# A change to a kernel

A Trainium2 kernel in raw Bass. Each change is traced through the code before it is run; then its result is given, and at the end why.

## The inputs

From the reference program:

~~~python
D_MODEL = 1024
BATCH = 1
SEQ = 512
DEPTH = 2
DEC_BATCH = 8
DEC_SEQ = 1
PAST_LEN = 4096
PAGE_SIZE = 128
N_META = 16
N_MIXERS = 2
N_RET_LAYERS = (DEPTH + 1) // 2
N_CONV_LAYERS = DEPTH // 2
RET_HEADS = 4
RET_DK = D_MODEL // RET_HEADS
RET_DV = 2 * RET_DK
RET_VDIM = RET_HEADS * RET_DV
RET_IN = 2 * D_MODEL + 2 * RET_VDIM
RET_CHUNK = 128
ROPE_BASE = 10000.0
CONV_DIM = D_MODEL
CONV_WIDTH = 3
D_FF = 2816
FFN_CONV_WIDTH = 3
NORM_EPS = 1e-6
GN_EPS = 1e-6
kernel_name = "retnet_shortconv_convffn_decoder_step"
_drawn_inputs = setup_inputs
def setup_inputs(seed: int = 0) -> dict:
    key = jax.random.key(seed)
    ks = jax.random.split(key, 20)
    nrm = jax.random.normal
    f32 = jnp.float32
    return {
        "x_prompt": nrm(ks[0], (BATCH, SEQ, D_MODEL), f32),
        "x_sample": nrm(ks[1], (DEC_BATCH, DEC_SEQ, D_MODEL), f32),
        "state_ret": 0.05 * nrm(ks[2], (N_RET_LAYERS, DEC_BATCH, RET_HEADS, RET_DK, RET_DV), f32),
        "state_conv": nrm(ks[3], (N_CONV_LAYERS, DEC_BATCH, CONV_WIDTH - 1, CONV_DIM), f32),
        "state_ffn": nrm(ks[4], (DEPTH, DEC_BATCH, FFN_CONV_WIDTH - 1, D_FF), f32),
        "meta_tokens": nrm(ks[5], (N_META, D_MODEL), f32),
        "norm_mix": 1.0 + 0.05 * nrm(ks[6], (DEPTH, D_MODEL), f32),
        "norm_ffn": 1.0 + 0.05 * nrm(ks[7], (DEPTH, D_MODEL), f32),
        "norm_final": 1.0 + 0.05 * nrm(ks[8], (D_MODEL,), f32),
        "w_ret_in": nrm(ks[9], (N_RET_LAYERS, D_MODEL, RET_IN), f32) * D_MODEL ** -0.5,
        "w_ret_out": nrm(ks[10], (N_RET_LAYERS, RET_VDIM, D_MODEL), f32) * RET_VDIM ** -0.5,
        "w_sc_in": nrm(ks[11], (N_CONV_LAYERS, D_MODEL, 3 * CONV_DIM), f32) * D_MODEL ** -0.5,
        "w_sc_conv": nrm(ks[12], (N_CONV_LAYERS, CONV_WIDTH, CONV_DIM), f32) * CONV_WIDTH ** -0.5,
        "w_sc_out": nrm(ks[13], (N_CONV_LAYERS, CONV_DIM, D_MODEL), f32) * CONV_DIM ** -0.5,
        "w_ffn_in": nrm(ks[14], (DEPTH, D_MODEL, 2 * D_FF), f32) * D_MODEL ** -0.5,
        "w_ffn_conv": nrm(ks[15], (DEPTH, FFN_CONV_WIDTH, D_FF), f32) * FFN_CONV_WIDTH ** -0.5,
        "b_ffn_conv": 0.02 * nrm(ks[16], (DEPTH, D_FF), f32),
        "w_ffn_out": nrm(ks[17], (DEPTH, D_FF, D_MODEL), f32) * D_FF ** -0.5,
    }
def setup_inputs(seed=0):
    import zlib
    import numpy as np
    out = dict(_drawn_inputs(seed))
    spreads = {}
    factors = {'b_ffn_conv': 3.849}
    for name, (base, spread) in spreads.items():
        noise = np.random.default_rng([zlib.crc32(name.encode()), seed]).standard_normal(out[name].shape)
        drawn = base * np.exp(spread * noise) if base else spread * noise
        out[name] = __import__('jax').numpy.asarray(drawn.astype(out[name].dtype))
    for name, factor in factors.items():
        out[name] = (out[name] * factor).astype(out[name].dtype)
    return out
~~~

## The kernel

This version passes the check below. Parts that the changes do not touch are left out, as marked.

~~~python
from contextlib import ExitStack
import numpy as np
import concourse.bass as bass
from concourse import mybir
F32 = mybir.dt.float32
F32R = mybir.dt.float32r
ACT = mybir.ActivationFunctionType
ALU = mybir.AluOpType
P = 128
D = 1024
KD = D // P
N_META, SEQ, NB = 16, 512, 8
TP = N_META + SEQ
T = TP + NB
HEADS, DK, DV = 4, 256, 512
VDIM = HEADS * DV
DFF = 2816
JF = DFF // P
PAST = 4096
EPS = 1e-6
BLK = [(128 * j, min(128, TP - 128 * j)) for j in range(5)]
PCOL = [0, 536, 936, 1208, 1352]
PTOT = 1376
CUT = 256
TILE = 32
C_RET = 8
N_RET = T - C_RET
N_SC = T - 12
UNIT = 1024
NR, NS = 2, 4
U_HEAD = 16
U_FFN_IN = [HEADS * U_HEAD, HEADS * U_HEAD + 44 + 22 + 24 + 8]
U_FFN_OUT = [u + 44 for u in U_FFN_IN]
U_SC_IN = U_FFN_OUT[0] + 22
U_SC_OUT = U_SC_IN + 24
U_ALL = U_FFN_OUT[1] + 22
X_SETUP = 0
PAIR_A, PAIR_B = (1, 2), (0, 3)
PAIRS = (PAIR_A, PAIR_B)
INNER = (1, 2, 3, 1)
DOWN = PAIR_A + PAIR_B
XW_RET = X_SETUP + 8 * HEADS
XW_FFN = [XW_RET + 8, XW_RET + 24]
XW_SC = XW_RET + 16
N_CONST = 7
PR_ZERO = N_CONST + 2
K_LAG = 2
Z_AT = (2, 4, 7, 8)
SEED = 3
FF_CONV, FF_BIAS, FF_ROWS = 32, 38, 40
D_MIX, D_FFN, D_FINAL, D_CONV, D_STATE, D_ROWS = 0, 2, 4, 5, 8, 24
def build(nc, io):
    ctx = ExitStack()
    def sem(name):
        return ctx.enter_context(nc.semaphore(name))
    def sb(name, shape, dt=F32, scope=ctx):
        return scope.enter_context(nc.sbuf_tensor(name, shape, dt))
    with ctx:
        X = sb("x_res", [P, KD, T])
        with ExitStack() as s0:
            YT = sb("y_t", [P, KD, 520], scope=s0)
        HH = sb("h_hi", [P, KD * T + P], F32R)
        HL = sb("h_lo", [P, KD * T + P], F32R)
        RAW = sb("w_raw", [P, NR, UNIT])
        WH = sb("w_hi", [P, NS, UNIT], F32R)
        WL = sb("w_lo", [P, NS, UNIT], F32R)
        TMP = sb("tmp", [P, 5, T])
        R = sb("rms", [P, T])
        RN = sb("rms_rows", [P, 5])
        CF = sb("ffn_consts", [P, JF, FF_ROWS])
        CD = sb("model_consts", [P, KD, D_ROWS])
        GF = [sb(f"ffn_last{l}", [P, 10, JF]) for l in range(2)]
        GC = sb("conv_last", [P, 10, KD])
        IDENT = sb("ident", [P, P])
        MEAN_D = sb("mean_d", [P, P])
        MEAN_V = sb("mean_v", [P, P])
        EPST = sb("eps", [P, 1])
        SEEDT = sb("seed", [P, 8])
        SEL = sb("row_sum", [P, NB])
        KV = TMP[:].rearrange("p a n -> p (a n)")[:, 2 * T:2 * T + 2 * DV]
        PS = ctx.enter_context(nc.psum_tensor("ps", [P, 8, 512], F32))
        VSCR = nc.dram_tensor("v_scratch", (NB, DV), F32, kind="Internal").ap()
        with ExitStack() as s1:
            SQ = sb("x_squares", [P, KD, T], scope=s1)
        with ExitStack() as s2:
            with ExitStack() as s3:
                VB = sb("v_bcast", [P, NB, DV], scope=s3)
            ZRH = sb("ret_z_hi", [P, 4, N_RET], F32R, scope=s2)
            ZRL = sb("ret_z_lo", [P, 4, N_RET], F32R, scope=s2)
            S = sb("states", [P, NB, 2 * DV], scope=s2)
            O = sb("q_k_or_out", [P, 4, T], scope=s2)
            Q, K = O[:, 0:2, :], O[:, 2:4, :]
            V = sb("v_rows", [P, 5, DV], scope=s2)
            KN = sb("k_rows", [P, 5, DK], scope=s2)
            G = sb("gate", [P, 4 * N_RET], scope=s2)
            PR = sb("scores", [P, PTOT], scope=s2)
            OS = sb("dec_out_rows", [P, DV], scope=s2)
            QG = sb("dec_q", [P, 2, NB], scope=s2)
            QM = sb("dec_q_spread", [P, 2, 96], scope=s2)
            KD8 = sb("dec_k", [P, 2, NB], scope=s2)
            DEC = sb("decay", [P, TP + 6 + 24], scope=s2)
            COS = sb("cos_r", [P, T], scope=s2)
            SIN = sb("sin_r", [P, T], scope=s2)
        with ExitStack() as s4:
            ZH = sb("z_hi", [P, JF, N_SC], F32R, scope=s4)
            ZL = sb("z_lo", [P, JF, N_SC], F32R, scope=s4)
        with ExitStack() as s5:
            YN = sb("y_rows", [P, 5, D], scope=s5)
# ... lines 109 to 114 left out
        v_sent, kv_sent, copied, sent = (
            sem("v_sent"), sem("kv_sent"), sem("copied"), sem("sent"))
        vb_in = [sem(f"vb_in{half}") for half in range(2)]
        head_stored, rows_seen = sem("head_stored"), sem("rows_seen")
        const_ready = sem("const_ready")
        unit_done = sem("unit_done")
        first_q_done = sem("first_q_done")
        half_in, half_hi, half_lo = sem("first_half_in"), sem("first_half_hi"), sem("first_half_lo")
        qk_scaled = sem("qk_scaled")
        stat_done, rows_stat = sem("stat_done"), sem("rows_stat")
        score_done, knat_done, kv_done = sem("score_done"), sem("knat_done"), sem("kv_done")
        inner_done, samp_done, ot_done = sem("inner_done"), sem("samp_done"), sem("ot_done")
        gstat_done, gate2_done = sem("gstat_done"), sem("gate2_done")
        y_t = sem("y_t_done")
        down_done = sem("down_done")
        hi_ready = sem("hi_ready")
        h_hi, h_sq, rstd, rows_rstd = sem("h_hi_ready"), sem("h_sq"), sem("rstd"), sem("rows_rstd")
        v_ready, kn_ready, kv_ready = sem("v_ready"), sem("kn_ready"), sem("kv_ready")
        samp_kv, o_ready, os_ready = sem("samp_kv"), sem("o_ready"), sem("os_ready")
# ... lines 134 to 138 left out
        h_lo, ss_sum, r_ready, rn_ready = sem("h_lo_ready"), sem("ss_sum"), sem("r_ready"), sem("rn_ready")
        rope, qm_ready, p_ready, s_upd = sem("rope"), sem("qm_ready"), sem("p_ready"), sem("s_upd")
# ... lines 141 to 148 left out
        def spans(w):
            w0 = w + (-w) % 4
            at = 0 if w0 == w else 512 - w0
            return ((0, at, w0), (1, 0, 2 * w - w0))
        def halves(ap, a=2):
            if a == 2 and spans(ap.shape[-1] // 2)[0][1]:
                return ap
            return ap.rearrange("p (a n) -> p a n", a=a)
        def slot(s, w):
            at = spans(w)[0][1]
            if at:
                return PS[:].rearrange("p b n -> p (b n)")[:, 1024 * s + at:1024 * s + at + 2 * w]
            return PS[:, 2 * s:2 * s + 2, 0:w]
        def h_cols(t, k, c, n):
            return t[:, k * T + c:k * T + c + n]
        w_all = io["w_units"]
        block = ctx.enter_context(nc.Block())
        @block.gpsimd
        def _(pool):
            pool.memset(IDENT[:], 0.0).then_inc(const_ready, 1)
            pool.memset(MEAN_D[:], 1.0 / D).then_inc(const_ready, 1)
            pool.memset(MEAN_V[:], 1.0 / DV).then_inc(const_ready, 1)
            pool.memset(EPST[:], EPS).then_inc(const_ready, 1)
            pool.memset(HH[:, KD * T:].bitcast(F32), 0.0).then_inc(const_ready, 1)
            pool.memset(HL[:, KD * T:].bitcast(F32), 0.0).then_inc(const_ready, 1)
            pool.wait_ge(const_ready, 1)
            pool.affine_select(out=IDENT[:], in_=IDENT[:], compare_op=ALU.not_equal, fill=1.0, base=0,
                               pattern=[[-1, P]], channel_multiplier=1).then_inc(const_ready, 1)
            pool.memset(SEEDT[:, 0:1], 0.0).then_inc(unit_done, NS)
            pool.memset(SEEDT[:, 1:2], 0.0).then_inc(hi_ready, NR)
            pool.memset(SEEDT[:, 2:3], 0.0).then_inc(lo_ready, NR)
            pool.memset(SEEDT[:, 3:4], 0.0).then_inc(up_read, SEED)
            pool.memset(SEEDT[:, 4:5], 0.0).then_inc(sc_read, SEED)
            pool.memset(QM[:], 0.0).then_inc(const_ready, 1)
            pool.memset(PR[:, TP:T], 0.0).then_inc(const_ready, 1)
        @block.sync
        def _(sp):
            def load(c, m=0, i=0):
                need = m * i + (c + 1)
                sp.wait_ge(hi_ready, need)
                sp.wait_ge(lo_ready, need)
                if c == U_SC_IN + 4:
                    sp.sem_inc(head_stored, 1)
                src = w_all[bass.ds(m * i + c, 1)].rearrange("o p n -> (o p) n")
                sp.dma_start(RAW[:, c % NR, :], src).then_inc(raw_in[c % NR], 16)
            def in_heads(h, n):
                load(n, U_HEAD, h)
            def x_tile(k):
                sp.dma_start(X[:, k, :], io["x_all"][:, k, :]).then_inc(x_in[k], 16)
            st_in = io["state_ret"][0].rearrange("b h (i e) v -> b h i (e v)", e=2)
            st_out = io["ret_s"][0].rearrange("b h (i e) v -> b h i (e v)", e=2)
            kv_dst = io["ret_p"][0, 0].rearrange("h (i e) v -> h i (e v)", e=2)
            sp.dma_start(RAW[:, 0, 0:512], w_all[0, :, 0:512]).then_inc(half_in, 16)
            x_tile(0)
            sp.dma_start(CD[:], io["model_consts"]).then_inc(const_in, 16)
            sp.dma_start(RAW[:, 0, 512:], w_all[0, :, 512:]).then_inc(raw_in[0], 16)
            x_tile(1)
            in_heads(0, 1)
# ... lines 207 to 216 left out
            def head(h, first):
                for n in range(4 if first else 0, 6):
                    in_heads(h, n)
                if first:
                    sp.wait_ge(ss_sum, 7)
                else:
                    sp.wait_ge(s_upd, NB * h)
                sp.dma_start(DEC[:], io["decay"][h]).then_inc(dec_in, 16)
                for b in range(NB):
                    if not first:
                        sp.wait_ge(s_out[b], 16 * h)
                    sp.dma_start(S[:, b, :], st_in[b, h]).then_inc(s_in[b], 16)
                    if b == 3:
                        in_heads(h, 6)
                for n in range(7, 14):
                    in_heads(h, n)
                sp.wait_ge(v_ready, 3 * h + 1)
                sp.dma_start(VSCR, V[16:24, 4, :]).then_inc(v_sent, 16)
                sp.wait_ge(v_sent, 16 * h + 16)
                for half in range(2):
                    b = half * NB // 2
                    sp.dma_start(VB[:, b:b + NB // 2, :], VSCR[b:b + NB // 2, :].partition_broadcast(P)).then_inc(vb_in[half], 16)
                sp.wait_ge(kv_ready, h + 1)
                sp.dma_start(kv_dst[h], KV).then_inc(kv_sent, 16)
                for b in range(NB):
                    sp.wait_ge(s_upd, NB * h + (b + 1))
                    sp.dma_start(st_out[b, h], S[:, b, :]).then_inc(s_out[b], 16)
                for n in range(14, 16):
                    in_heads(h, n)
# ... lines 246 to 250 left out
            def ffn_units(l):
                with sp.Fori(0, JF // 2) as i:
                    for n in range(4):
                        load(U_FFN_IN[l] + n, 4, i)
                for n in range(22):
                    load(U_FFN_OUT[l] + n)
                    if n == 4:
                        sp.wait_ge(gf_kept, JF * (l + 1))
                        sp.dma_start(io["ffn_last"][l], GF[l][:].rearrange("p t j -> p (t j)")).then_inc(sent, 16)
# ... lines 260 to 277 left out
        def _(pe):
            mm = pe.matmul
            def three(s, w, lhs, xh, xl, first, last):
                wh, wl = lhs
                for n, (a, b) in enumerate(((wh, xh), (wh, xl), (wl, xh))):
                    lo = 0
                    for half, at, n_col in spans(w):
                        out = mm(PS[:, 2 * s + half, at:at + n_col], a, b[:, lo:lo + n_col],
                                 start=first and n == 0, stop=last and n == 2)
                        lo += n_col
                return out
            def unit_ready(c, m=0, i=0):
                pe.wait_ge(lo_ready, m * i + (NR + c + 1))
            def lhs_pair(c, kk, e):
                lo = kk * 256 + e * P
                return WH[:, c % NS, lo:lo + P], WL[:, c % NS, lo:lo + P]
            def pair_of_k(c0, slots, c, w, m=0, i=0, h_ready=None, between=None):
                for half in range(2):
                    unit_ready(c + half, m, i)
                    for kk in range(4):
                        k = 4 * half + kk
                        if h_ready is not None:
                            pe.wait_ge(h_lo, h_ready + k + 1)
                        for e in range(2):
                            out = three(slots[e], w, lhs_pair(c + half, kk, e),
                                        h_cols(HH, k, c0, 2 * w), h_cols(HL, k, c0, 2 * w), k == 0, k == KD - 1)
                        if k == 4 and between is not None:
                            between()
                    out.then_inc(unit_done, 1)
            def statistic(s, ones, src, w):
                lo = 0
                for half, at, n_col in spans(w):
                    out = mm(PS[:, 2 * s + half, at:at + n_col], ones[:], src[:, lo:lo + n_col], start=True, stop=True)
                    lo += n_col
                return out
            def norm_statistic(norm, x_all, n):
                pe.wait_ge(ss_sum, 7 * (norm + 1))
                pe.wait_ge(x_written, x_all)
                statistic(3, MEAN_D, TMP[:, 2, 0:n], n // 2).then_inc(stat_done, 1)
            def first_qk():
                pe.wait_ge(const_ready, N_CONST)
                def part(c, slot_no, k, e):
                    return three(slot_no, T // 2, lhs_pair(c, k % 4, e), h_cols(HH, k, 0, T), h_cols(HL, k, 0, T),
                                 k == 0, k == KD - 1)
# ... lines 322 to 341 left out
                    part(2 * (k // 4) + 1, PAIR_B[0], k, 0)
                for k in range(KD):
                    out = part(2 * (k // 4) + 1, PAIR_B[1], k, 1)
                    if k == 3:
                        out.then_inc(unit_done, 2)
                out.then_inc(unit_done, 1)
                pe.wait_ge(ss_sum, 7)
                pe.wait_ge(rope, 4)
                statistic(1, MEAN_D, TMP[:, 2, :], T // 2).then_inc(stat_done, 1)
                for b in range(5):
                    n = min(P, T - b * P)
                    out = mm(PS[0:n, 3, 300 + b:301 + b], TMP[:, 2, b * P:b * P + n], MEAN_D[:, 0:1], start=True, stop=True)
                out.then_inc(rows_stat, 1)
            def head(h, first, last):
                if first:
                    first_qk()
                else:
                    pe.wait_ge(x_written, 8 * h + (X_SETUP - 2))
                    pair_of_k(0, PAIR_A, 0, T // 2, U_HEAD, h)
                    pe.wait_ge(x_written, 8 * h + X_SETUP)
                    pair_of_k(0, PAIR_B, 2, T // 2, U_HEAD, h)
                banks = [2, 3, 4, 5, 0]
                pe.wait_ge(rope, 12 * h + 4)
                for n in range(4, 8):
                    unit_ready(n, U_HEAD, h)
                    for b in ((2, 3, 4, 0, 1) if first else range(5)):
                        if n == 4 and b == 4:
                            pe.wait_ge(rope, 12 * h + 10)
                        if first and n == 4 and b == 0:
                            pe.wait_ge(rstd, 1)
                            pe.wait_ge(rows_rstd, 2)
                        for kk in range(2):
                            k = 2 * (n - 4) + kk
                            xh, xl = h_cols(HH, k, b * P, P), h_cols(HL, k, b * P, P)
                            wh = WH[:, n % NS, kk * DV:(kk + 1) * DV]
                            wl = WL[:, n % NS, kk * DV:(kk + 1) * DV]
                            for q, (a, c) in enumerate(((xh, wh), (xl, wh), (xh, wl))):
                                out = mm(PS[:, banks[b], :], a, c, start=k == 0 and q == 0, stop=k == KD - 1 and q == 2)
                    out.then_inc(unit_done, 1)
                pe.wait_ge(rope, 12 * h + 12)
                if first:
                    pe.wait_ge(qk_scaled, 4)
                for j, (m0, mn) in enumerate(BLK):
                    for e in range(2):
                        at = (j % 2) * DK + e * P
                        out = pe.transpose(PS[0:mn, (6, 6, 7, 7, 1)[j], at:at + P], K[:, e, m0:m0 + mn], IDENT[:])
                    if j in (3, 4):
                        out.then_inc(knat_done, 1)
                where = [None, (4, 0), (5, 0), (0, 0), (0, 144)]
                for j, (m0, mn) in enumerate(BLK):
                    if j == 0:
                        pe.wait_ge(v_some, 2 * h + 1)
                        pe.wait_ge(v_ready, 3 * h + 2)
                    if j == 1:
                        pe.wait_ge(v_some, 2 * h + 2)
                        pe.wait_ge(v_ready, 3 * h + 3)
                    for e in range(2):
                        if j == 0:
# ... lines 400 to 403 left out
                            bank, at = where[j]
                            if j == 4:
                                mn, m1 = 24, T
                            else:
                                m1 = TP
                            out = mm(PS[0:mn, bank, at:at + m1 - m0], K[:, e, m0:m0 + mn], Q[:, e, m0:m1], start=e == 0, stop=e == 1)
                    if j in (0, 2, 4):
                        out.then_inc(score_done, 1)
                pe.wait_ge(kn_ready, 5 * h + 5)
                for e in range(2):
                    for j, (m0, mn) in enumerate(BLK):
                        out = mm(PS[:, 6 + e, :], KN[0:mn, j, e * P:(e + 1) * P], V[0:mn, j, :], start=j == 0, stop=j == 4)
                out.then_inc(kv_done, 1)
                pe.wait_ge(qm_ready, 3 * h + 3)
                for b0 in (0, 4):
                    for c in range(4):
                        pe.wait_ge(s_in[b0 + c], 16 * h + 16)
                    for e in range(2):
                        for c in range(4):
# ... lines 423 to 426 left out
                pe.wait_ge(p_ready, 5 * h + 5)
                pe.wait_ge(const_ready, PR_ZERO)
                for dt in range(4):
                    if dt == 2:
# ... lines 431 to 450 left out
                row.then_inc(ot_done, 1)
                def gate_part(u, slots, kk, e):
                    k = 4 * (u % 2) + kk
                    return three(slots[e], N_RET // 2, lhs_pair(u, kk, e), h_cols(HH, k, C_RET, N_RET),
                                 h_cols(HL, k, C_RET, N_RET), k == 0, k == KD - 1)
# ... lines 456 to 487 left out
                for p, kks in ((0, (0, 1)), (1, (0, 1)), (0, (2, 3)), (1, (2, 3)), (2, (0, 1, 2, 3)), (3, (0, 1, 2, 3))):
# ... lines 489 to 495 left out
                    for kk in kks:
                        if p == 0:
                            pe.wait_ge(z_lo, 4 * h + (kk + 1))
                        for e in range(2):
                            out = three(slots[e], N_RET // 2, lhs_pair(12 + p, kk, e), ZRH[:, kk, :], ZRL[:, kk, :], kk == 0, kk == 3)
# ... lines 501 to 509 left out
                def body(i, first):
                    if first:
                        pe.wait_ge(x_written, x_all - 2)
                        pair_of_k(c0, PAIR_A, u0, w, h_ready=8 * norm, between=lambda: norm_statistic(norm, x_all, n_in))
                        pe.wait_ge(rstd, norm + 1)
                    else:
                        pe.wait_ge(up_read, 2 * i + (JF * l + SEED))
                        pair_of_k(c0, PAIR_A, u0, w, 4, i)
                        pe.wait_ge(gate_read, 2 * i + JF * l)
                    pair_of_k(c0, PAIR_B, u0 + 2, w, 4, i)
# ... lines 520 to 583 left out
            def y_rows(bank, b, half):
                n = P if b < 4 else NB
                for k in range(4 * half, 4 * half + 4):
                    if b == 0:
                        pe.wait_ge(y_ready, k + 1)
                    out = pe.transpose(PS[0:n, bank, (k % 4) * P:(k % 4 + 1) * P], YT[:, k, b * P:b * P + n], IDENT[:])
                out.then_inc(y_t, 1)
# ... lines 591 to 600 left out
            out.then_inc(rows_stat, 1)
            pe.wait_ge(rows_rstd, 4)
            y_rows(7, 3, 1)
            pe.wait_ge(y_out, 2)
# ... lines 605 to 607 left out
        def _(act):
            fn = act.activation
            def split_hi(c, m=0, i=0):
                act.wait_ge(unit_done, m * i + (c + 1))
                rounds = c // NR + 1
                act.wait_ge(raw_in[c % NR], (16 * m // NR) * i + 16 * rounds)
                fn(WH[:, c % NS, :], RAW[:, c % NR, :], ACT.Copy).then_inc(hi_ready, 1)
            def norm_tile(k, norm, c, n, g):
                if g is not None:
                    fn(h_cols(HH, k, c, n), X[:, k, c:c + n], ACT.Copy, scale=CD[:, k, g:g + 1]).then_inc(h_hi, 1)
                else:
                    fn(YT[:, k, :], X[:, k, c:c + n], ACT.Copy, scale=CD[:, k, D_FINAL:D_FINAL + 1]).then_inc(y_ready, 1)
                if k >= 2:
                    act.wait_ge(ss_sum, 7 * norm + k - 1)
                fn(TMP[:, k % 2, 0:n], X[:, k, c:c + n], ACT.Square).then_inc(h_sq, 1)
            def root(s, w, dst, done):
                fn(dst, slot(s, w), ACT.Sqrt, bias=EPST[:]).then_inc(done, 1)
            act.wait_ge(const_ready, N_CONST)
            fn(SEEDT[:, 7:8], EPST[:], ACT.Square).then_inc(warm, 1)
            act.wait_ge(half_in, 16)
            fn(WH[:, 0, 0:512], RAW[:, 0, 0:512], ACT.Copy).then_inc(half_hi, 1)
            act.wait_ge(const_in, 16)
            def square_x(k):
                fn(SQ[:, k, :], X[:, k, :], ACT.Square).then_inc(h_sq, 1)
            for k in range(KD):
                act.wait_ge(x_in[k], 16)
                fn(h_cols(HH, k, 0, T), X[:, k, :], ACT.Copy, scale=CD[:, k, D_MIX:D_MIX + 1]).then_inc(h_hi, 1)
                if k == 0:
                    act.wait_ge(unit_done, 1)
                    act.wait_ge(raw_in[0], 16)
                    fn(WH[:, 0, 512:], RAW[:, 0, 512:], ACT.Copy).then_inc(hi_ready, 1)
                if k in (1, 3, 4):
                    split_hi((1, 2, 3)[k // 2 if k < 4 else 2])
                if k > 0:
                    square_x(k - 1)
            square_x(KD - 1)
            split_hi(NS)
            fn(SEEDT[:, 6:7], EPST[:], ACT.Sqrt).then_inc(warm, 1)
            split_hi(NS + 1)
            split_hi(NS + 2)
            act.wait_ge(stat_done, 1)
            act.wait_ge(rows_stat, 1)
            root(1, T // 2, halves(R[:]), rstd)
            fn(RN[:, 0:4], PS[:, 3, 300:304], ACT.Sqrt, bias=EPST[:]).then_inc(rows_rstd, 1)
            fn(RN[0:24, 4:5], PS[0:24, 3, 304:305], ACT.Sqrt, bias=EPST[0:24, :]).then_inc(rows_rstd, 1)
            def head(h, first, last):
                for n in range(3 if first else 0, 5):
                    split_hi(n + NS, U_HEAD, h)
                for n in range(5, 7):
                    split_hi(n + NS, U_HEAD, h)
                act.wait_ge(unit_done, U_HEAD * h + (NS + 8))
                act.wait_ge(rn_ready, 2)
                for b in (4, 0, 3):
                    n = P if b < 4 else 24
                    fn(V[0:n, b, :], PS[0:n, (2, 3, 4, 5, 0)[b], :], ACT.Copy, scale=RN[0:n, b:b + 1]).then_inc(v_ready, 1)
                split_hi(7 + NS, U_HEAD, h)
                act.wait_ge(dec_in, 16 * h + 16)
                act.wait_ge(knat_done, 2 * h + 1)
                for j, (m0, mn) in enumerate(BLK):
                    if j == 4:
                        act.wait_ge(knat_done, 2 * h + 2)
                    src = PS[0:mn, (6, 6, 7, 7, 1)[j], (j % 2) * DK:(j % 2 + 1) * DK]
                    fn(KN[0:mn, j, :], src, ACT.Copy, scale=DEC[0:mn, TP + j:TP + j + 1]).then_inc(kn_ready, 1)
                def outer(b):
                    if b in (0, NB // 2):
                        act.wait_ge(vb_in[b // (NB // 2)], 16 * h + 16)
                    if b >= 2:
                        act.wait_ge(s_upd, 8 * h + (b - 1))
                    for e in range(2):
                        at = (b % 2) * 1024 + e * DV
                        fn(G[:, at:at + DV], VB[:, b, :], ACT.Copy, scale=KD8[:, e, b:b + 1]).then_inc(samp_kv, 1)
                outer(0)
                outer(1)
                act.wait_ge(kv_done, h + 1)
                fn(KV, PS[:, 6:8, :].rearrange("p e v -> p (e v)"), ACT.Copy).then_inc(kv_ready, 1)
                act.wait_ge(samp_done, h + 1)
                fn(OS[:], PS[:, 1, :], ACT.Copy).then_inc(os_ready, 1)
                for dt in range(4):
                    outer(dt + 2)
                    act.wait_ge(inner_done, 4 * h + (dt + 1))
                    at = 1024 * INNER[dt] + CUT
                    fn(O[:, dt, :], PS[:].rearrange("p b n -> p (b n)")[:, at:at + T], ACT.Copy).then_inc(o_ready, 1)
                outer(6)
                outer(7)
# ... lines 692 to 699 left out
                def silu(t):
                    act.wait_ge(g_lin, 4 * h + (t + 1))
                    g = G[:, t * N_RET:(t + 1) * N_RET]
                    fn(g, g, ACT.Silu).then_inc(g_silu, 1)
                def z_round(dt):
                    act.wait_ge(z_mul, 8 * h + Z_AT[dt])
                    fn(ZRH[:, dt, :], O[:, dt, C_RET:], ACT.Copy).then_inc(z_hi, 1)
                silu(0)
                silu(1)
# ... lines 709 to 729 left out
            def ffn(l, norm_no):
                c0, n_in = (8, 528) if l == 0 else (12, 524)
                n_out, u0 = n_in - 4, U_FFN_IN[l]
                def body(i, first):
# ... lines 734 to 738 left out
                    for t in range(2):
                        act.wait_ge(up_read, 2 * i + (JF * l + SEED + t + 1))
                        j = 2 * i + t
                        fn(TMP[:, 2 + t, 0:n_out - NB], TMP[:, t, 2:n_out - 6], ACT.Identity,
                           bias=CF[:, bass.ds(j, 1), FF_BIAS + l], scale=CF[:, bass.ds(j, 1), FF_CONV + 3 * l]).then_inc(conv_some, 1)
                        fn(TMP[:, 2 + t, n_out - NB:n_out], CF[:, bass.ds(j, 1), 16 * l:16 * l + NB].rearrange("p o b -> p (o b)"),
                           ACT.Copy).then_inc(conv_some, 1)
                    split_hi(u0 + 2 + NS, 4, i)
                    for t in range(2):
# ... lines 748 to 757 left out
            def down_norm(l, norm_no, c, n, g):
                for m in range(22):
                    if m % 11 == 10:
                        for k in range(4 * (m // 11), 4 * (m // 11) + 4):
                            act.wait_ge(x_written, XW_FFN[l] - 8 + k + 1)
                            norm_tile(k, norm_no, c, n, g)
                    c_u = U_FFN_OUT[l] + m + NS
                    if c_u < U_ALL:
                        split_hi(c_u)
            ffn(0, 1)
            down_norm(0, 2, 12, N_SC, D_MIX + 1)
            def sc_body(i, first):
                for pair in range(2):
# ... lines 771 to 775 left out
                    for t in range(2):
                        j = 4 * i + 2 * pair + t
                        act.wait_ge(sc_read, 12 * i + (SEED + 6 * pair + 3 + t))
                        fn(TMP[:, 2 + t, 2:N_SC - NB], TMP[:, t, 0:N_SC - NB - 2], ACT.Copy,
                           scale=CD[:, bass.ds(j, 1), D_CONV]).then_inc(conv_some, 1)
                        fn(TMP[:, 2 + t, N_SC - NB:N_SC], CD[:, bass.ds(j, 1), D_STATE:D_STATE + NB].rearrange("p o b -> p (o b)"),
                           ACT.Copy).then_inc(conv_some, 1)
                    for n in range(4, 6):
                        split_hi(U_SC_IN + NS + 6 * pair + n, 12, i)
                    for t in range(2):
                        act.wait_ge(sc_read, 12 * i + (SEED + 6 * pair + 5 + t))
                        fn(ZH[:, bass.ds(4 * i + 2 * pair + t, 1), :].rearrange("p o n -> p (o n)"), TMP[:, 2 + t, 0:N_SC],
                           ACT.Copy).then_inc(ff_hi, 1)
            sc_body(0, True)
            with act.Fori(1, 2) as i:
# ... lines 791 to 797 left out
            ffn(1, 3)
            fn(SEEDT[:, 6:7], EPST[:], ACT.Sqrt).then_inc(warm, 1)
            down_norm(1, 4, 16, 520, None)
            act.wait_ge(rows_stat, 2)
            fn(RN[:, 0:4], PS[:, 7, 0:4], ACT.Sqrt, bias=EPST[:]).then_inc(rows_rstd, 1)
            fn(RN[0:NB, 4:5], PS[0:NB, 7, 4:5], ACT.Sqrt, bias=EPST[0:NB, :]).then_inc(rows_rstd, 1)
            act.wait_ge(rn_ready, 4)
            for b in range(3):
                fn(YN[:, b, 512:], PS[:, (0, 1, 6)[b], :], ACT.Copy, scale=RN[:, b:b + 1]).then_inc(end_act, 1)
            act.wait_ge(y_t, 8)
            fn(YN[:, 3, 512:], PS[:, 7, :], ACT.Copy, scale=RN[:, 3:4]).then_inc(end_act, 1)
        @block.vector
        def _(dve):
            tt, ts, stt = dve.tensor_tensor, dve.tensor_scalar, dve.scalar_tensor_tensor
            def split_lo(c, m=0, i=0):
                dve.wait_ge(hi_ready, m * i + (NR + c + 1))
                tt(WL[:, c % NS, :], RAW[:, c % NR, :], WH[:, c % NS, :].bitcast(F32), ALU.subtract).then_inc(lo_ready, 1)
            def norm_tile(k, norm, c, n, g):
                if g is not None:
                    dve.wait_ge(h_hi, 8 * norm + k + 1)
                    stt(h_cols(HL, k, c, n), X[:, k, c:c + n], CD[:, k, g:g + 1], h_cols(HH, k, c, n).bitcast(F32),
                        ALU.mult, ALU.subtract).then_inc(h_lo, 1)
                dve.wait_ge(h_sq, 8 * norm + k + 1)
                if k == 1:
                    tt(TMP[:, 2, 0:n], TMP[:, 0, 0:n], TMP[:, 1, 0:n], ALU.add).then_inc(ss_sum, 1)
                elif k > 1:
                    dve.wait_ge(ss_sum, 7 * norm + k - 1)
                    tt(TMP[:, 2, 0:n], TMP[:, 2, 0:n], TMP[:, k % 2, 0:n], ALU.add).then_inc(ss_sum, 1)
            dve.wait_ge(const_ready, N_CONST)
            for r in (0, 4):
                dve.tensor_copy(SEL[:, r:r + 4], IDENT[:, r:r + 3 * TILE + 4:TILE + 1]).then_inc(sel_ready, 1)
            dve.wait_ge(half_hi, 1)
            tt(WL[:, 0, 0:512], RAW[:, 0, 0:512], WH[:, 0, 0:512].bitcast(F32), ALU.subtract).then_inc(half_lo, 1)
            dve.wait_ge(const_in, 16)
            for k in range(KD):
# ... lines 833 to 836 left out
                if k == 0:
                    dve.wait_ge(hi_ready, NR + 1)
                    tt(WL[:, 0, 512:], RAW[:, 0, 512:], WH[:, 0, 512:].bitcast(F32), ALU.subtract).then_inc(lo_ready, 1)
                if k in (1, 3, 4):
                    split_lo((1, 2, 3)[k // 2 if k < 4 else 2])
                if k >= 2:
                    dve.wait_ge(h_sq, k)
                    if k == 2:
                        tt(TMP[:, 2, :], SQ[:, 0, :], SQ[:, 1, :], ALU.add).then_inc(ss_sum, 1)
                    else:
                        dve.wait_ge(ss_sum, k - 2)
                        tt(TMP[:, 2, :], TMP[:, 2, :], SQ[:, k - 1, :], ALU.add).then_inc(ss_sum, 1)
            dve.wait_ge(h_sq, KD)
            dve.wait_ge(ss_sum, KD - 2)
            tt(TMP[:, 2, :], TMP[:, 2, :], SQ[:, KD - 1, :], ALU.add).then_inc(ss_sum, 1)
            n_prep = 0
            def prepare(dst, s0, s1, w0, w1, bias, n):
                nonlocal n_prep
                dve.wait_ge(prep_step, n_prep)
                a = TMP[:, 3, 0:n * NB].rearrange("p (j b) -> p j b", b=NB)
                c = TMP[:, 4, 0:n * NB].rearrange("p (j b) -> p j b", b=NB)
                wide = [P, n, NB]
                for o, x, y, op in ((a, s0, w0.broadcast_to(wide), ALU.mult), (c, s1, w1.broadcast_to(wide), ALU.mult),
                                    (a, a, c, ALU.add), (dst, a, bias.broadcast_to(wide) if bias is not None else None, ALU.add)):
                    if y is None:
                        dve.tensor_copy(o, x).then_inc(prep_step, 1)
                    else:
                        tt(o, x, y, op).then_inc(prep_step, 1)
                    n_prep += 1
                    dve.wait_ge(prep_step, n_prep)
            def prepare_all():
                dve.wait_ge(ffn_in, 16)
                for l in range(2):
                    st = CF[:, :, 16 * l:16 * l + 16].rearrange("p j (b r) -> p j r b", r=2)
                    w0 = FF_CONV + 3 * l
                    prepare(CF[:, :, 16 * l:16 * l + NB], st[:, :, 0, :], st[:, :, 1, :], CF[:, :, w0:w0 + 1],
                            CF[:, :, w0 + 1:w0 + 2], CF[:, :, FF_BIAS + l:FF_BIAS + l + 1], JF)
                st = CD[:, :, D_STATE:D_STATE + 16].rearrange("p j (b r) -> p j r b", r=2)
                prepare(CD[:, :, D_STATE:D_STATE + NB], st[:, :, 0, :], st[:, :, 1, :], CD[:, :, D_CONV:D_CONV + 1],
                        CD[:, :, D_CONV + 1:D_CONV + 2], None, KD)
            split_lo(NS)
            dve.wait_ge(tab_in, 32)
            def first_scale():
                dve.wait_ge(rstd, 1)
                dve.reciprocal(R[:], R[:]).then_inc(r_ready, 1)
                dve.wait_ge(rows_rstd, 2)
                dve.reciprocal(RN[:, 0:4], RN[:, 0:4]).then_inc(rn_ready, 1)
                dve.reciprocal(RN[0:24, 4:5], RN[0:24, 4:5]).then_inc(rn_ready, 1)
                dve.wait_ge(r_ready, 1)
                for t in (Q, K):
                    for e in range(2):
                        tt(t[:, e, :], t[:, e, :], R[:], ALU.mult).then_inc(qk_scaled, 1)
                tt(COS[:], COS[:], R[:], ALU.mult).then_inc(cr_ready, 1)
                tt(SIN[:], SIN[:], R[:], ALU.mult).then_inc(cr_ready, 1)
            def head(h, first, last):
                def rotate(dst, slots, scale, at):
                    p0, p1 = slot(slots[0], T // 2), slot(slots[1], T // 2)
                    t0, t1 = TMP[:, 0, :], TMP[:, 1, :]
                    for out, src, tab in ((dst[:, 0, :], p0, COS), (t0, p1, SIN), (dst[:, 1, :], p0, SIN), (t1, p1, COS)):
                        stt(halves(out), src, scale, halves(tab[:]), ALU.mult, ALU.mult).then_inc(rope, 1)
                    dve.wait_ge(rope, 12 * h + (at + 4))
                    tt(dst[:, 0, :], dst[:, 0, :], t0, ALU.subtract).then_inc(rope, 1)
                    tt(dst[:, 1, :], dst[:, 1, :], t1, ALU.add).then_inc(rope, 1)
                if not first:
                    split_lo(NS, U_HEAD, h)
                    split_lo(NS + 1, U_HEAD, h)
                if first:
                    dve.wait_ge(first_q_done, 1)
                else:
                    dve.wait_ge(cr_ready, 2)
                    dve.wait_ge(unit_done, U_HEAD * h + (NS + 2))
                rotate(Q, PAIR_A, 1.0, 0)
                if first:
                    split_lo(NS + 1)
                split_lo(NS + 2, U_HEAD, h)
                if not first:
                    split_lo(NS + 3, U_HEAD, h)
                dve.wait_ge(rope, 12 * h + 6)
                dve.wait_ge(unit_done, U_HEAD * h + (NS + 4))
                rotate(K, PAIR_B, DK ** -0.5, 6)
                dve.wait_ge(rope, 12 * h + 12)
                if first:
                    first_scale()
                    split_lo(NS + 3)
                    prepare_all()
                    dve.wait_ge(qk_scaled, 4)
                dve.wait_ge(const_ready, N_CONST + 1)
                dve.wait_ge(dec_in, 16 * h + 16)
                dve.tensor_copy(KD8[:], K[:, :, TP:T]).then_inc(qm_ready, 1)
                ts(QG[:], Q[:, :, TP:T], DEC[:, TP + 5:TP + 6], None, ALU.mult).then_inc(qm_ready, 1)
                dve.wait_ge(qm_ready, 3 * h + 2)
                dve.tensor_copy(QM[:, :, 0:NB * NB:NB + 1], QG[:]).then_inc(qm_ready, 1)
                split_lo(NS + 4, U_HEAD, h)
                for n in range(5, 7):
                    split_lo(NS + n, U_HEAD, h)
                dve.wait_ge(unit_done, U_HEAD * h + (NS + 8))
                for b in (1, 2):
                    ts(V[:, b, :], PS[:, 2 + b, :], RN[:, b:b + 1], None, ALU.mult).then_inc(v_some, 1)
                split_lo(NS + 7, U_HEAD, h)
                dve.wait_ge(score_done, 3 * h + 1)
                tt(halves(PR[:, 0:TP]), slot(1, 264), halves(DEC[:, 0:TP]), ALU.mult).then_inc(p_ready, 1)
                dve.wait_ge(score_done, 3 * h + 2)
                tt(PR[:, PCOL[1]:PCOL[2]], PS[:, 4, 0:400], DEC[:, 0:400], ALU.mult).then_inc(p_ready, 1)
                tt(PR[:, PCOL[2]:PCOL[3]], PS[:, 5, 0:272], DEC[:, 0:272], ALU.mult).then_inc(p_ready, 1)
                dve.wait_ge(score_done, 3 * h + 3)
                tt(PR[:, PCOL[3]:PCOL[4]], PS[:, 0, 0:144], DEC[:, 0:144], ALU.mult).then_inc(p_ready, 1)
                tt(PR[0:24, PCOL[4]:PTOT], PS[0:24, 0, 144:168], DEC[0:24, TP + 6:TP + 30], ALU.mult).then_inc(p_ready, 1)
                def channel_sum(cols, at, dts):
                    acc = TMP[:, 4, cols.start - C_RET:cols.stop - C_RET]
                    for dt in dts:
                        if dt > 1:
                            dve.wait_ge(o_sum, 6 * h + (at + dt - 1))
                        tt(acc, O[:, 0, cols] if dt == 1 else acc, O[:, dt, cols], ALU.add).then_inc(o_sum, 1)
                def update(b):
                    if b == 0:
                        dve.wait_ge(samp_done, h + 1)
                    dve.wait_ge(s_in[b], 16 * h + 16)
                    dve.wait_ge(samp_kv, 16 * h + (2 * b + 2))
                    at = (b % 2) * 1024
                    stt(S[:, b, :], S[:, b, :], DEC[:, TP + 5:TP + 6], G[:, at:at + 1024], ALU.mult, ALU.add).then_inc(s_upd, 1)
# ... lines 957 to 980 left out
                def gate_linear(t):
                    tt(halves(G[:, t * N_RET:(t + 1) * N_RET]), slot((PAIR_A + PAIR_B)[t], N_RET // 2), halves(R[:, C_RET:]),
                       ALU.mult).then_inc(g_lin, 1)
                def normalise(dt):
                    tt(O[:, dt, C_RET:], O[:, dt, C_RET:], TMP[:, 4, 0:N_RET], ALU.mult).then_inc(z_mul, 1)
                def z_product(dt):
                    dve.wait_ge(g_silu, 4 * h + (dt + 1))
                    dve.wait_ge(z_mul, 8 * h + (1, 3, 5, 6)[dt])
                    tt(O[:, dt, C_RET:], O[:, dt, C_RET:], G[:, dt * N_RET:(dt + 1) * N_RET], ALU.mult).then_inc(z_mul, 1)
                def z_rest(dt):
                    dve.wait_ge(z_hi, 4 * h + (dt + 1))
                    tt(ZRL[:, dt, :], O[:, dt, C_RET:], ZRH[:, dt, :].bitcast(F32), ALU.subtract).then_inc(z_lo, 1)
# ... lines 993 to 997 left out
                dve.wait_ge(g_std, h + 1)
                dve.reciprocal(TMP[:, 4, 0:N_RET], TMP[:, 4, 0:N_RET]).then_inc(g_rs, 1)
                dve.wait_ge(g_rs, h + 1)
                normalise(0)
# ... lines 1002 to 1199 left out
    def put(u, block):
        rows, cols = block.shape
        units[u] = block.reshape(rows // P, P, cols).transpose(1, 0, 2).reshape(P, UNIT)
# ... lines 1203 to 1228 left out
def feature_major(rows):
    n, width = rows.shape
    return rows.reshape(n, width // P, P).transpose(2, 1, 0)
_INS = ["state_ret", "state_conv", "state_ffn"]
_OUTS = [("y_prompt", (1, SEQ, D)), ("y_sample", (NB, 1, D)), ("ret_p", (1, 1, HEADS, DK, DV)),
         ("ret_s", (1, NB, HEADS, DK, DV)), ("ffn_last", (2, P, 10 * JF)), ("conv_last", (P, 10 * KD)),
         ("ffn_s0", (2, NB, DFF)), ("conv_s0", (NB, D))]
def kernel(**inputs):
# ... lines 1237 to 1249 left out
    for name, a in given.items():
        a = np.ascontiguousarray(a)
        arrays[f"in_{name}_dram"] = a
        io[name] = nc.dram_tensor(f"in_{name}_dram", a.shape, mybir.dt.from_np(a.dtype), kind="ExternalInput").ap()
    for name, shape in _OUTS:
        io[name] = nc.dram_tensor(f"out_{name}_dram", shape, F32, kind="ExternalOutput").ap()
# ... lines 1256 to 1264 left out
~~~

## The check

Each version is built for the chip and then run in the instruction-level simulator with its race detector on. The run must end, and the outputs must be finite and agree with the reference within bounds. A version can fail by a data race, a semaphore race, a deadlock, NaN or inf, wrong values, a read of memory that it has not written, or a refusal by the build. The simulator fills memory that was never written with NaN and refuses most reads of bytes that still belong to an earlier tile.

## Change 1, to the kernel above

~~~diff
--- before.py
+++ after.py
@@ -42,7 +42,7 @@
 XW_RET = X_SETUP + 8 * HEADS
 XW_FFN = [XW_RET + 8, XW_RET + 24]
 XW_SC = XW_RET + 16
-N_CONST = 7
+N_CONST = 9
 PR_ZERO = N_CONST + 2
 K_LAG = 2
 Z_AT = (2, 4, 7, 8)
@@ -75,9 +75,11 @@
         MEAN_D = sb("mean_d", [P, P])
         MEAN_V = sb("mean_v", [P, P])
         EPST = sb("eps", [P, 1])
+        HT = sb("h_tail", [P, KD, TILE])
         SEEDT = sb("seed", [P, 8])
         SEL = sb("row_sum", [P, NB])
         KV = TMP[:].rearrange("p a n -> p (a n)")[:, 2 * T:2 * T + 2 * DV]
+        VT = TMP[:, 4, 0:P]
         PS = ctx.enter_context(nc.psum_tensor("ps", [P, 8, 512], F32))
         VSCR = nc.dram_tensor("v_scratch", (NB, DV), F32, kind="Internal").ap()
         with ExitStack() as s1:
@@ -121,6 +123,7 @@
         first_q_done = sem("first_q_done")
         half_in, half_hi, half_lo = sem("first_half_in"), sem("first_half_hi"), sem("first_half_lo")
         qk_scaled = sem("qk_scaled")
+        h_tail, tail_read, v_tail = sem("h_tail"), sem("v_tail_raw_read"), sem("v_tail")
         stat_done, rows_stat = sem("stat_done"), sem("rows_stat")
         score_done, knat_done, kv_done = sem("score_done"), sem("knat_done"), sem("kv_done")
         inner_done, samp_done, ot_done = sem("inner_done"), sem("samp_done"), sem("ot_done")
@@ -171,6 +174,8 @@
             pool.memset(EPST[:], EPS).then_inc(const_ready, 1)
             pool.memset(HH[:, KD * T:].bitcast(F32), 0.0).then_inc(const_ready, 1)
             pool.memset(HL[:, KD * T:].bitcast(F32), 0.0).then_inc(const_ready, 1)
+            pool.memset(HT[:], 0.0).then_inc(const_ready, 1)
+            pool.memset(TMP[:, 3, 0:NB], 0.0).then_inc(const_ready, 1)
             pool.wait_ge(const_ready, 1)
             pool.affine_select(out=IDENT[:], in_=IDENT[:], compare_op=ALU.not_equal, fill=1.0, base=0,
                                pattern=[[-1, P]], channel_multiplier=1).then_inc(const_ready, 1)
@@ -192,6 +197,8 @@
                 src = w_all[bass.ds(m * i + c, 1)].rearrange("o p n -> (o p) n")
                 sp.dma_start(RAW[:, c % NR, :], src).then_inc(raw_in[c % NR], 16)
             def in_heads(h, n):
+                if 6 <= n <= 9:
+                    sp.wait_ge(tail_read, 4 * h + (n - 5))
                 load(n, U_HEAD, h)
             def x_tile(k):
                 sp.dma_start(X[:, k, :], io["x_all"][:, k, :]).then_inc(x_in[k], 16)
@@ -230,7 +237,7 @@
                         in_heads(h, 6)
                 for n in range(7, 14):
                     in_heads(h, n)
-                sp.wait_ge(v_ready, 3 * h + 1)
+                sp.wait_ge(v_tail, 4 * h + 4)
                 sp.dma_start(VSCR, V[16:24, 4, :]).then_inc(v_sent, 16)
                 sp.wait_ge(v_sent, 16 * h + 16)
                 for half in range(2):
@@ -348,9 +355,12 @@
                 pe.wait_ge(ss_sum, 7)
                 pe.wait_ge(rope, 4)
                 statistic(1, MEAN_D, TMP[:, 2, :], T // 2).then_inc(stat_done, 1)
-                for b in range(5):
-                    n = min(P, T - b * P)
-                    out = mm(PS[0:n, 3, 300 + b:301 + b], TMP[:, 2, b * P:b * P + n], MEAN_D[:, 0:1], start=True, stop=True)
+                for b in range(4):
+                    mm(PS[:, 3, 300 + b:301 + b], TMP[:, 2, b * P:b * P + P], MEAN_D[:, 0:1], start=True, stop=True)
+                flat = TMP[:].rearrange("p a n -> p (a n)")
+                for c in range(4):
+                    out = mm(PS[TILE * c:TILE * c + TILE, 3, 304:305], flat[:, 2 * T + 4 * P:2 * T + 4 * P + TILE], MEAN_D[:, 0:1],
+                             start=True, stop=True)
                 out.then_inc(rows_stat, 1)
             def head(h, first, last):
                 if first:
@@ -360,13 +370,20 @@
                     pair_of_k(0, PAIR_A, 0, T // 2, U_HEAD, h)
                     pe.wait_ge(x_written, 8 * h + X_SETUP)
                     pair_of_k(0, PAIR_B, 2, T // 2, U_HEAD, h)
-                banks = [2, 3, 4, 5, 0]
+                def v_tail_part(n):
+                    for kk in range(2):
+                        k = 2 * (n - 4) + kk
+                        for c in range(4):
+                            out = mm(PS[TILE * c:TILE * c + TILE, 0, 0:P], HT[:, k, :], RAW[:, n % NR, kk * DV + c * P:kk * DV + c * P + P],
+                                     start=k == 0, stop=k == KD - 1)
+                    out.then_inc(tail_read, 1)
                 pe.wait_ge(rope, 12 * h + 4)
+                pe.wait_ge(h_tail, 1)
                 for n in range(4, 8):
                     unit_ready(n, U_HEAD, h)
-                    for b in ((2, 3, 4, 0, 1) if first else range(5)):
-                        if n == 4 and b == 4:
-                            pe.wait_ge(rope, 12 * h + 10)
+                    if n > 4:
+                        v_tail_part(n)
+                    for b in ((2, 3, 0, 1) if first else range(4)):
                         if first and n == 4 and b == 0:
                             pe.wait_ge(rstd, 1)
                             pe.wait_ge(rows_rstd, 2)
@@ -376,7 +393,10 @@
                             wh = WH[:, n % NS, kk * DV:(kk + 1) * DV]
                             wl = WL[:, n % NS, kk * DV:(kk + 1) * DV]
                             for q, (a, c) in enumerate(((xh, wh), (xl, wh), (xh, wl))):
-                                out = mm(PS[:, banks[b], :], a, c, start=k == 0 and q == 0, stop=k == KD - 1 and q == 2)
+                                out = mm(PS[:, 2 + b, :], a, c, start=k == 0 and q == 0, stop=k == KD - 1 and q == 2)
+                        if n == 4 and b == (0 if first else 2):
+                            pe.wait_ge(rope, 12 * h + 10)
+                            v_tail_part(n)
                     out.then_inc(unit_done, 1)
                 pe.wait_ge(rope, 12 * h + 12)
                 if first:
@@ -410,6 +430,7 @@
                     if j in (0, 2, 4):
                         out.then_inc(score_done, 1)
                 pe.wait_ge(kn_ready, 5 * h + 5)
+                pe.wait_ge(v_tail, 4 * h + 4)
                 for e in range(2):
                     for j, (m0, mn) in enumerate(BLK):
                         out = mm(PS[:, 6 + e, :], KN[0:mn, j, e * P:(e + 1) * P], V[0:mn, j, :], start=j == 0, stop=j == 4)
@@ -648,8 +669,7 @@
             act.wait_ge(stat_done, 1)
             act.wait_ge(rows_stat, 1)
             root(1, T // 2, halves(R[:]), rstd)
-            fn(RN[:, 0:4], PS[:, 3, 300:304], ACT.Sqrt, bias=EPST[:]).then_inc(rows_rstd, 1)
-            fn(RN[0:24, 4:5], PS[0:24, 3, 304:305], ACT.Sqrt, bias=EPST[0:24, :]).then_inc(rows_rstd, 1)
+            fn(RN[:], PS[:, 3, 300:305], ACT.Sqrt, bias=EPST[:]).then_inc(rows_rstd, 2)
             def head(h, first, last):
                 for n in range(3 if first else 0, 5):
                     split_hi(n + NS, U_HEAD, h)
@@ -657,9 +677,9 @@
                     split_hi(n + NS, U_HEAD, h)
                 act.wait_ge(unit_done, U_HEAD * h + (NS + 8))
                 act.wait_ge(rn_ready, 2)
-                for b in (4, 0, 3):
-                    n = P if b < 4 else 24
-                    fn(V[0:n, b, :], PS[0:n, (2, 3, 4, 5, 0)[b], :], ACT.Copy, scale=RN[0:n, b:b + 1]).then_inc(v_ready, 1)
+                fn(VT, PS[:, 0, 0:P], ACT.Copy, scale=RN[:, 4:5]).then_inc(v_ready, 1)
+                for b in (0, 3):
+                    fn(V[:, b, :], PS[:, 2 + b, :], ACT.Copy, scale=RN[:, b:b + 1]).then_inc(v_ready, 1)
                 split_hi(7 + NS, U_HEAD, h)
                 act.wait_ge(dec_in, 16 * h + 16)
                 act.wait_ge(knat_done, 2 * h + 1)
@@ -849,6 +869,8 @@
             dve.wait_ge(h_sq, KD)
             dve.wait_ge(ss_sum, KD - 2)
             tt(TMP[:, 2, :], TMP[:, 2, :], SQ[:, KD - 1, :], ALU.add).then_inc(ss_sum, 1)
+            wide_tail = [P, KD, T - 4 * P]
+            tt(HT[:, :, 0:T - 4 * P], X[:, :, 4 * P:T], CD[:, :, D_MIX:D_MIX + 1].broadcast_to(wide_tail), ALU.mult).then_inc(h_tail, 1)
             n_prep = 0
             def prepare(dst, s0, s1, w0, w1, bias, n):
                 nonlocal n_prep
@@ -880,8 +902,7 @@
                 dve.wait_ge(rstd, 1)
                 dve.reciprocal(R[:], R[:]).then_inc(r_ready, 1)
                 dve.wait_ge(rows_rstd, 2)
-                dve.reciprocal(RN[:, 0:4], RN[:, 0:4]).then_inc(rn_ready, 1)
-                dve.reciprocal(RN[0:24, 4:5], RN[0:24, 4:5]).then_inc(rn_ready, 1)
+                dve.reciprocal(RN[:], RN[:]).then_inc(rn_ready, 2)
                 dve.wait_ge(r_ready, 1)
                 for t in (Q, K):
                     for e in range(2):
@@ -932,6 +953,10 @@
                 dve.wait_ge(unit_done, U_HEAD * h + (NS + 8))
                 for b in (1, 2):
                     ts(V[:, b, :], PS[:, 2 + b, :], RN[:, b:b + 1], None, ALU.mult).then_inc(v_some, 1)
+                    if b == 1:
+                        dve.wait_ge(v_ready, 3 * h + 1)
+                        for c in range(4):
+                            dve.tensor_copy(V[0:24, 4, c * P:(c + 1) * P], VT[TILE * c:TILE * c + 24, :]).then_inc(v_tail, 1)
                 split_lo(NS + 7, U_HEAD, h)
                 dve.wait_ge(score_done, 3 * h + 1)
                 tt(halves(PR[:, 0:TP]), slot(1, 264), halves(DEC[:, 0:TP]), ALU.mult).then_inc(p_ready, 1)
~~~

### Trace

1. The hunks in order.
 - `N_CONST` goes from 7 to 9, so `PR_ZERO` becomes 11.
 - New buffer `HT` [P, 8, 32] in SBUF; `VT` aliases `TMP[:, 4, 0:128]`.
 - New semaphores `h_tail`, `tail_read`, `v_tail`.
 - Pool gains memsets of `HT` and `TMP[:, 3, 0:NB]`.
 - SP `in_heads` waits on `tail_read` for n = 6..9; the `VSCR` store waits on `v_tail` instead of `v_ready`.
 - PE row statistic for block 4 becomes four 32-row matmuls into bank 3, column 304.
 - PE `v_tail_part(n)` multiplies `HT` by `RAW[:, n % NR]` into bank 0, columns 0:128, four quadrants; the main loop covers blocks 0..3 in banks 2..5.
 - PE waits `v_tail` before the KV matmuls.
 - ACT `RN` root and `V` copies change, and DVE `RN` reciprocal becomes one op.
 - DVE writes `HT` and unpacks `VT` into `V[0:24, 4, :]`.

2. Constants. Pool now issues eight memsets with one increment each before the select, and the select makes nine, equal to `N_CONST`. The `QM` memset gives 10, matching `const_ready, N_CONST + 1`; the `PR` memset gives 11 = `PR_ZERO`. The count closes.

3. Row statistic. `flat[:, 2 * T + 4 * P:... + TILE]` with T = 536 spans elements 1584 to 1616. Row 2 ends at 1608, so the last 8 are `TMP[:, 3, 0:8]`, zeroed by Pool and covered by `pe.wait_ge(const_ready, N_CONST)`. Outputs start at partitions 0, 32, 64, 96, the legal column-tile starts. Each is a single group with `start=True`, so nothing is pending whose bits could be cleared. `RN[:]` then reads five fully written columns, and the increments of 2 match the waits of 2. This part holds.

4. `HT`. Its 24 live columns are X times the scale, written on DVE after `h_sq` reached 8, hence after ACT read every X tile. Columns 24..31 are zero from Pool. PE waits `h_tail, 1`. Written before read.

5. `VT` against `prepare_all`. Is `TMP[:, 4, 0:128]` still used by `prepare` (up to 176 columns) when ACT writes `VT`? `unit_done` 12 alone needs only `split_lo(7)`, which precedes `prepare_all` in DVE order. However, ACT first runs `split_hi(10)`, needing unit 10's transfer; `load(10)` waits `lo_ready` 11, meaning `split_lo(8)`, which DVE issues after the last `prep_step` wait. That chain orders the two uses.

6. Bank 0. `v_tail_part(4)` starts after `rope, 12 * h + 10`, when the four K products have read slots 0 and 3. Each quadrant has one group, with start at k = 0 and stop at k = 7. No other matmul writes bank 0 until the score matmuls. They follow `v_ready, 3 * h + 2`, behind the `VT` read. Accumulation is intact.

7. RAW slot reuse. `v_tail_part(n)` reads `RAW[:, n % 2]` directly, so loads of 6, 7, 8, 9 must follow tails 4, 5, 6, 7. `sp.wait_ge(tail_read, 4 * h + (n - 5))` gives 1, 2, 3, 4 for head 0, which is exact protection. The question is whether tail 4 can happen before unit 6 is loaded.

8. Who needs unit 6 in head 0? ACT, before its `head`, runs `split_hi(NS)`, `split_hi(NS + 1)`, `split_hi(NS + 2)`. The last has c = 6: it waits `raw_in[0]` at 16 * (6 // 2 + 1) = 64, the four slot-0 completions of units 0, 2, 4 and 6. Only after that does ACT reach `act.wait_ge(stat_done, 1)` and `root(1, T // 2, halves(R[:]), rstd)`.

9. What does tail 4 need? For `first`, the PE order at n = 4 is blocks 2, 3, 0, 1. At b == 0 PE does `pe.wait_ge(rstd, 1)` and `pe.wait_ge(rows_rstd, 2)`, and `v_tail_part(4)` comes only after block 0's matmuls and `pe.wait_ge(rope, 12 * h + 10)`. So `tail_read` cannot leave 0 until `rstd` is 1.

10. Closing the ring. SP reaches `in_heads(0, 6)` at b == 3 in `head` and waits `tail_read` 1. `tail_read` 1 needs PE past `rstd` 1. `rstd` 1 needs ACT past `split_hi(6)`. `split_hi(6)` needs `raw_in[0]` 64, which needs that same SP load. The increment source for slot 0 could only be another even unit; later loads sit behind SP's blocked wait. The sole writer of `tail_read` is `v_tail_part`. The first left-out SP lines precede `head`, whose printed loop starts at n = 4 when first, so unit 6 belongs to the printed call.

11. Second ring, independent of the root. PE waits `rope` 10. DVE issues `rotate(K, PAIR_B, ...)` only after `split_lo(NS + 2, U_HEAD, h)`, which waits `hi_ready` at 2 + 6 + 1 = 9: two seeds and seven splits, unit 6 included. That again needs the load SP withholds. In the previous code, load 6 waited only `hi_ready` and `lo_ready` 7, splits 0..4, so no PE value-matmul progress was required. For h > 0 the same ring exists: `split_lo(NS + 2)` and `split_lo(NS + 3)` precede K's rotation, while load 6 waits `tail_read` 4h + 1.

12. Remaining places. `VT[TILE * c:TILE * c + 24, :]` to `V[0:24, 4, ...]` is a single-input copy starting at a legal quadrant. `v_tail` counts 4 per head and its waits read 4h + 4. `sb("h_tail")` and `sem("h_tail")` share a string; the Trainium skill does not say whether that is refused, so nothing is rested on it. The matmul of fp32 `HT` with fp32 `RAW` matches dtypes.

13. Weighing. Arithmetic, banks and aliasing hold. The new guard on loading unit 6 depends on tail 4, which depends on ACT and DVE work queued behind unit 6. The cycle involves only waits in program order on each queue, so no schedule avoids it. It is met in head 0, before any output is produced. The forecast is that the run stops with the engines waiting on each other.

Verdict before the run: it deadlocks (chance of passing: 2 in 100).

### Result

The version deadlocked.

~~~text
DeadlockException: Deadlock detected!
simulate(): machine quiescent with 7 timeline(s) still parked — deadlock:
  Core 0: ACT waits for SP, SP waits for PE, PE waits for ACT.
  The program has branches, so an instruction said to be still to come may never run.
  Core 0: ACT is stuck at I-8989 (Activation, kernel.py:635): raw_in0 (Sem111) is 48 and must be >= 64. SP I-111 (DMACopy, kernel.py:198) would add 16, but comes 1 instruction after I-110, where SP is stuck; 61 more instructions would add to it.
  Core 0: SP is stuck at I-110 (EventSemaphore, just before kernel.py:198): v_tail_raw_read (Sem146) is 0 and must be >= 1. PE I-1040 (Matmult, kernel.py:377) would add 1, but comes 14 instructions after I-1025, where PE is stuck; 15 more instructions would add to it.
  Core 0: PE is stuck at I-1025 (EventSemaphore, just before kernel.py:396): rstd (Sem163) is 0 and must be >= 1. ACT I-8992 (Activation, kernel.py:645) would add 1, but comes 2 instructions after I-8989, where ACT is stuck; 3 more instructions would add to it.
  Core 0: PL is stuck at I-11798 (EventSemaphore, just after kernel.py:188): barrier_Pool_Activation_PE_DVE_SP_gather (Sem96) is 0 and must be >= 4. SP I-11795 (Drain, just after kernel.py:281) would add 1, but comes 384 instructions after I-110, where SP is stuck; 3 more instructions would add to it.
  Core 0: DVE is stuck at I-10243 (TensorTensor, kernel.py:834): hi_ready (Sem160) is 8 and must be >= 9. ACT I-8989 (Activation, kernel.py:635) would add 1, but ACT is stuck at it; 149 more instructions would add to it.
~~~

## Trying a fix

Steps 10 and 11 found both rings: ACT lacks `raw_in0` 64, SP lacks `v_tail_raw_read` 1, PE lacks `rstd` 1, and DVE lacks `hi_ready` 9. Unit 6's high split must follow the roots; DVE's unit 6 and 7 splits must follow K's rotation. The RAW guard stays.

~~~diff
--- before.py
+++ after.py
@@ -666,5 +666,4 @@
             fn(SEEDT[:, 6:7], EPST[:], ACT.Sqrt).then_inc(warm, 1)
             split_hi(NS + 1)
-            split_hi(NS + 2)
             act.wait_ge(stat_done, 1)
             act.wait_ge(rows_stat, 1)
@@ -672,5 +671,5 @@
             fn(RN[:], PS[:, 3, 300:305], ACT.Sqrt, bias=EPST[:]).then_inc(rows_rstd, 2)
             def head(h, first, last):
-                for n in range(3 if first else 0, 5):
+                for n in range(2 if first else 0, 5):
                     split_hi(n + NS, U_HEAD, h)
                 for n in range(5, 7):
@@ -930,10 +929,10 @@
                 if first:
                     split_lo(NS + 1)
+                dve.wait_ge(rope, 12 * h + 6)
+                dve.wait_ge(unit_done, U_HEAD * h + (NS + 4))
+                rotate(K, PAIR_B, DK ** -0.5, 6)
                 split_lo(NS + 2, U_HEAD, h)
                 if not first:
                     split_lo(NS + 3, U_HEAD, h)
-                dve.wait_ge(rope, 12 * h + 6)
-                dve.wait_ge(unit_done, U_HEAD * h + (NS + 4))
-                rotate(K, PAIR_B, DK ** -0.5, 6)
                 dve.wait_ge(rope, 12 * h + 12)
                 if first:
~~~

Tail 4 then needs only splits through unit 5, the roots and K's rotation, none behind load 6. Tails 5 to 7 release loads 7 to 9 in turn. Every split still occurs once and in order, so the semaphore counts and space are unchanged. The remaining risk is a race on `VT` or `V`, or an ordering in left-out lines, which the deadlock hid; the printed chains make either less likely than a pass. Chance of passing: 84 in 100.

The patched version passed the check.

The run confirms that both rings are gone with the RAW guard and the split tail kept; no chip ran the patched version. It cures the fault. It gives up unit 6's high split ahead of the roots, unit 6's low split ahead of K's rotation and, in the later heads, unit 7's low split ahead of K's rotation. The ACT move is not a must, as the paragraph before the patch has it: by the code, tail 4 placed before PE's `rstd` wait would also break that ring. Neither move was run alone.

## Why change 1 failed

Each queue stops at an unmet wait, so a ring of such waits stays shut when every missing increment lies behind another of them; the rule comes from the code and the message. Before the change, only the splits read `RAW`, and the waits of `load` on `hi_ready` and `lo_ready` protected the slots at a head's loads 6 to 9 without any progress of PE's value matmuls of that head. A chip would hang too.

The trace in hindsight. The forecast was right. Steps 8 to 10 decided it, and the message names the same three waits. Step 11's second ring shows at DVE; its claim for later heads follows from the code, and no run tested it, since the failing version stopped in head 0 and the patched version has neither ring. Step 10 leaned on left-out SP lines by an argument from the printed loop, and the message confirms that SP is held at that load. Step 12's doubt about `h_tail` naming both a buffer and a semaphore is settled: the program built and ran. The patched version's pass also bears out the arithmetic, banks and aliasing that the trace had accepted.

To carry over. When a load into a reused slot gains a wait on a new consumer of the old contents, list everything that consumer waits for, and check that no engine must first process the withheld load before supplying it.
